# A change to a kernel

A Trainium2 kernel in Tile. Each change is traced through the code before it is run; then its result is given, and at the end why.

## The inputs

From the reference program:

~~~python
D_MODEL = 1024
BATCH = 1
SEQ = 512
DEPTH = 1
MIX_WIDTH = D_MODEL
DN_HEADS = 4
DN_HEAD_DIM = MIX_WIDTH // 2 // DN_HEADS
DN_WIDTH = DN_HEADS * DN_HEAD_DIM
CONV_WIDTH = 4
CHUNK = 64
POOL_WINDOWS = (2, 4, 8, 16)
POOL_GROUPS = len(POOL_WINDOWS)
POOL_WIDTH = MIX_WIDTH - DN_WIDTH
POOL_GROUP_DIM = POOL_WIDTH // POOL_GROUPS
IN_WIDTH = 4 * DN_WIDTH + 2 * DN_HEADS + POOL_WIDTH
PEER_HEADS = 8
N_KEYS = 128
N_EXPERTS = N_KEYS * N_KEYS
PEER_QUERY_DIM = 256
PEER_HALF = PEER_QUERY_DIM // 2
PEER_TOPK = 16
PEER_TOKEN_BLOCK = 128
EPS = 1e-6
N_MIXERS = 4
N_HEADS = 16
HEAD_DIM = D_MODEL // N_HEADS
SB_BLOCK = 128
GMLP_BLOCK = 128
GMLP_WIDTH = 2 * D_MODEL
GMLP_GROUPS = 8
CONV_WIDTH_2 = 3
BAND_CHUNKS = 8
REL_CLIP = 128
D_FF = -(-8 * D_MODEL // (3 * 256)) * 256
_drawn_inputs = setup_inputs
def setup_inputs(seed=0):
    out = dict(first_inputs(seed))
    for name, value in second_inputs(seed + 1).items():
        if name != "x":
            out[name + "_2"] = value
    return out
def setup_inputs(seed=0):
    import zlib
    import numpy as np
    out = dict(_drawn_inputs(seed))
    spreads = {}
    factors = {'dn_norm_w': 48.773,
     'pool_scale': 34.355,
     'norm_final_w': 22.349,
     'norm_ffn_w': 19.918,
     'ada_b_2': 13.255,
     'norm_g_2': 6.059}
    for name, (base, spread) in spreads.items():
        noise = np.random.default_rng([zlib.crc32(name.encode()), seed]).standard_normal(out[name].shape)
        drawn = base * np.exp(spread * noise) if base else spread * noise
        out[name] = __import__('jax').numpy.asarray(drawn.astype(out[name].dtype))
    for name, factor in factors.items():
        out[name] = (out[name] * factor).astype(out[name].dtype)
    return out
~~~

## The kernel

This version passes the check below. Parts that the changes do not touch are left out, as marked.

~~~python
import concourse.bass as bass
import concourse.tile as tile
from concourse import mybir
F32 = mybir.dt.float32
F32R = mybir.dt.float32r
BF16 = mybir.dt.bfloat16
I32 = mybir.dt.int32
U32 = mybir.dt.uint32
AF = mybir.ActivationFunctionType
OP = mybir.AluOpType
AX = mybir.AxisListType
PSUM = bass.MemoryType.PSUM
P = 128
ST = 512
NT = 4
D = 1024
KT = 8
H = 4
EPS = 1e-6
SPILL = 74
DT = ST - P
LOOK = 2
SPARSE_AHEAD = 4
ACT_BUFS = 4
FILL_QUERY = [0, 1, 1, 1, 1, 2, 1, 3]
FILL_DELTA = list(range(25, 34)) + list(range(37, 41))
PO = (3, 2, 1, 0)
PLAG = 2
STAG = 2
O_AHEAD = 2
SCALE_DVE = [(0, 1, 2, 3), (3,), (3,), (3,)]
DIAG = [(), (), (3,), (3,)]
LO_POOL = [(), (), ((0, 0), (0, 1)), ((0, 0), (0, 1), (1, 0), (1, 1))]
HEAD0, HEAD1, HEAD2, HEAD3 = (1, 2), (0, 1), (0, 1), (0, 1)
HEAD4 = (1,)
ATT_STEPS = (5, 11)
LEAD0 = 4
LEAD = [
    [(None, 0)], [(None, 1)], [(None, 2)], [],
    [(0, 0), (0, 1), (0, 2), (0, 3), (None, 3)], [(0, 4), (0, 5), (1, 0), (1, 1)], [(0, 6), (1, 2), (1, 3)],
    [(1, 4), (1, 5)], [(1, 6)],
]
ATT_ABS = [(0,), (1,)]
ADA_DELTA = 30
FILL_DECODE = 3
FILL_GATES = 2
REST = 208
GBUFS = 3
GQ = 2
NEG = -1e30
CONSTS = ["ident", "iota", "ones", "revcum"]
LEVELS = [1, 2, 4, 8, 16, 32]
def host_consts(np):
    i = np.arange(P)[:, None]
    j = np.arange(P)[None, :]
    same = (i // 64) == (j // 64)
    c = {}
    c["ident"] = i == j
    c["iota"] = np.broadcast_to(j, (P, P))
    c["ones"] = np.ones((P, P))
    c["tri"] = same & (i <= j)
    c["blk"] = same
    c["negmask"] = np.where(same & (i <= j), 0.0, NEG)
    c["revcum"] = np.where(i >= j, -1.0, 0.0)
    cols = [c[n] for n in CONSTS]
    masks = [c["tri"], c["blk"], c["negmask"]]
    for s in LEVELS:
        m = (i // (2 * s) == j // (2 * s)) & ((i // s) % 2 == 1) & ((j // s) % 2 == 0)
        masks.append(m.T)
    for s in LEVELS[1:5]:
        m = (i // (2 * s) == j // (2 * s)) & ((i // s) % 2 == 1) & ((j // s) % 2 == 0)
        masks.append(m)
    f = lambda x: np.ascontiguousarray(np.concatenate([np.asarray(a, np.float32) for a in x], 1))
    t = np.arange(16)[None, :] + 1
    w = np.array([2, 4, 8, 16])[:, None]
    cnt = (1.0 / np.minimum(t, w)).astype(np.float32).reshape(1, 64)
    return f(cols), f(masks), np.ascontiguousarray(np.broadcast_to(cnt, (P, 64)))
def host_layout(np, a):
    cc = np.ascontiguousarray
    def wform(w):
        k, n = w.shape
        return cc(w.reshape(KT, P, n // P, P).transpose(2, 1, 0, 3).reshape(n // P, P, D))
    def tform(w):
        k, n = w.shape
        return cc(w.reshape(4, 2, P, n // ST, ST).transpose(3, 0, 2, 1, 4).reshape(-1, P, D))
    def cols(v):
        return v.reshape(-1, P).T
    w_in = a["w_in"][0]
    f_in = a["ffn_w_in_2"][0]
# ... lines 90 to 121 left out
class Net:
    def __init__(self, tc, d, out, taps=None):
        self.tc, self.nc, self.d, self.out = tc, tc.nc, d, out
        self.taps = taps or {}
        self.n = 0
    def t(self, pool, shape, dt=F32, tag=None, bufs=None):
        self.n += 1
        kw = {}
        if tag:
            kw["tag"] = tag
        if bufs:
            kw["bufs"] = bufs
        return pool.tile(shape, dt, name=f"{tag or 't'}_{self.n}", **kw)
    def tap(self, name, ap, sl=None):
        if name in self.taps:
            dst = self.taps[name] if sl is None else self.taps[name][sl]
            self.nc.sync.dma_start(dst, ap)
    def sb(self, name, space=None, bufs=1, **kw):
        if space is not None:
            kw["space"] = space
        if space != bass.MemoryType.DRAM:
            kw["reuse_waits"] = "tile"
        return self.tc.tile_pool(name=name, bufs=bufs, **kw)
    def bank(self):
        return self.t(self.ps, [P, ST], tag="bank")
    def exp_ln_table(self, after):
        with self.tc.issue_after(after.ins):
            return self.nc.scalar.preload_act_table_set("natural_log_exp_and_others")
    def split(self, src, tag="w", lo_engine=None, hi_engine=None):
# ... lines 151 to 154 left out
        raw = self.t(self.wp, [P, D], tag="raw", bufs=self.raw_bufs)
        nc.sync.dma_start(raw, src)
        if tag == "w" and self.wq is None:
            tag = "u"
        pool = self.wq if tag == "w" else self.wp
# ... lines 160 to 167 left out
    def split_early(self, *srcs):
        for src in srcs:
            self.early[src.tensor.name, src.offset] = self.split(src)
    def mm3(self, ps, l, r, start, stop):
        nc = self.nc
        nc.tensor.matmul(ps, l[0], r[0], start=start, stop=False)
        nc.tensor.matmul(ps, l[0], r[1], start=False, stop=False)
        nc.tensor.matmul(ps, l[1], r[0], start=False, stop=stop)
    def wform(self, src, act, lo_engine=None, cols=slice(0, ST), tag="w"):
        key = (src.tensor.name, src.offset)
        if key in self.begun:
            w, ps, cols = self.begun.pop(key)
        else:
            w, ps = self.split(src, tag, lo_engine), self.bank()
            if cols.stop < ST:
                self.begun[key] = w, ps, slice(cols.stop, ST)
        for k in range(KT):
            self.mm3(ps[:, cols], (w[0][:, k * P:(k + 1) * P], w[1][:, k * P:(k + 1) * P]),
                     (act[0][:, k, cols], act[1][:, k, cols]), k == 0, k == KT - 1)
        return ps
    def head(self, src, act, lo_engine=None, tag="w"):
        self.wform(src, act, lo_engine, slice(0, ST // 2), tag)
    def tform(self, src, base, act, dh, done, lo_engine=None):
        lead = self.lead.pop((src.tensor.name, dh), None)
        ws, banks = lead or ([self.split(src[base + 4 * dh + c], "u", lo_engine) for c in range(4)], [])
        for T in range(NT):
            led = T < len(banks)
            ps = banks[T] if led else self.bank()
            for k in range(KT - 1 if led else 0, KT):
                self.tform_mm(ps, ws, act, T, k)
            done(T, ps)
    def tform_mm(self, ps, ws, act, T, k):
        w = ws[k // 2]
        cs = slice((k % 2) * ST, (k % 2 + 1) * ST)
        self.mm3(ps, (act[0][:, k, T * P:(T + 1) * P], act[1][:, k, T * P:(T + 1) * P]),
                 (w[0][:, cs], w[1][:, cs]), k == 0, k == KT - 1)
    def tform_lead(self, src, act, plan):
        nc, ws, banks = self.nc, [], []
        self.lead[src.tensor.name, 0] = ws, banks
        for step in plan:
            for T, k in step:
                if T is None:
                    ws.append(self.split(src[k], "u" if k < 3 else "w", nc.gpsimd))
                    continue
                if k == 0:
                    banks.append(self.bank())
                self.tform_mm(banks[T], ws, act, T, k)
            yield
    def rstd(self, pool, ss, width, n):
        nc = self.nc
        ms = self.t(pool, [P, n], tag=f"ms{n}", bufs=2)
        r = self.t(pool, [P, n], tag=f"rs{n}", bufs=2)
        nc.vector.tensor_scalar(ms, ss, 1.0 / width, EPS, OP.mult, OP.add)
        nc.gpsimd.tensor_tensor(r, ms, self.nhalf.to_broadcast([P, n]), op=OP.pow)
        return r
    def half_ms(self, src, junk, ms=None):
        nc = self.nc
        ss = self.t(self.cp, [P, 1], tag="ss", bufs=4)
        nc.scalar.activation(junk, src, AF.Square, accum_out=ss)
        out = self.t(self.cp, [P, 1], tag="msh", bufs=8)
        nc.vector.tensor_scalar(out, ss, 1.0 / D, EPS if ms is None else ms, OP.mult, OP.add)
        return out
    def row_rstd(self, x, T, junk):
        nc, ms = self.nc, None
        if T < NT - 1:
            ss = self.t(self.cp, [P, 1], tag="ss", bufs=4)
            nc.scalar.activation(junk, x[:, T, :], AF.Square, accum_out=ss)
            return self.rstd(self.cp, ss, D, 1)
        for dh in range(2):
            cs = slice(dh * ST, (dh + 1) * ST)
            ms = self.half_ms(x[:, T, cs], junk[:, cs], ms)
        return self.ms_rstd(ms)
    def ms_rstd(self, ms):
        nc = self.nc
        r = self.t(self.cp, [P, 1], tag="rs1", bufs=2)
        nc.gpsimd.tensor_tensor(r, ms, self.nhalf, op=OP.pow)
        return r
    def norm_begin(self):
        return (self.t(self.ap, [P, KT, ST], F32R, tag="actT_h"), self.t(self.ap, [P, KT, ST], F32R, tag="actT_l"))
# ... lines 247 to 281 left out
    def build(self, stop=None):
# ... lines 283 to 286 left out
        with self.sb("cp") as cp, self.sb("wp") as wp, self.sb("dp", bass.MemoryType.DRAM) as dp, \
                self.sb("ps", PSUM, bufs=8) as ps:
# ... lines 289 to 309 left out
            qk = self.tc.alloc_tile_pool(name="qk", bufs=1, side="right", reuse_waits="tile")
            with self.sb("mp") as self.mp:
                halves = self.mixer1(qk)
                with self.sb("wq") as self.wq, self.sb("ap") as self.ap:
# ... lines 314 to 319 left out
    def mixer1(self, qk):
# ... lines 321 to 343 left out
        with self.sb("ap1") as self.ap:
# ... lines 345 to 355 left out
            with self.sb("pa") as pa:
# ... lines 357 to 359 left out
                def gate_products():
                    psb = self.bank()
                    for k in range(KT):
                        for part in ((0, 1) if k == 0 else (1, 0)):
                            n = 8 if part else 16
                            nc.tensor.matmul(psb[0:n, :], wb[:, k, 0:n], hT[part][:, k, :], start=k + part == 0,
                                             stop=k == KT - 1 and not part, skip_group_check=True)
                    baT = self.t(pa, [P, ST + 3], tag="cv", bufs=2)[0:16, 0:ST]
                    nc.vector.tensor_copy(baT, psb[0:16, :])
# ... lines 369 to 374 left out
                def gates():
                    bcol = lambda a, b: dnrow[:, None, a:b].to_broadcast([P, NT, b - a])
                    nc.scalar.activation(beta, ba[:, :, 0:4], AF.Exp, scale=-1.0)
                    nc.vector.tensor_scalar(beta, beta, 1.0, None, OP.add)
                    nc.vector.reciprocal(beta, beta)
                    z = col("gz")
                    nc.vector.tensor_tensor(z, ba[:, :, 4:8], bcol(132, 136), op=OP.add)
                    nc.vector.scalar_tensor_tensor(tmp, z, -1.0, z, op0=OP.mult, op1=OP.min)
                    nc.scalar.activation(tmp, tmp, AF.Exp)
                    nc.scalar.activation(tmp, tmp, AF.Ln, bias=1.0)
                    nc.vector.scalar_tensor_tensor(tmp, z, 0.0, tmp, op0=OP.max, op1=OP.add)
                    ea = self.t(pa, [P, 4], tag="ea")
                    nc.scalar.activation(ea, dnrow[:, 128:132], AF.Exp)
                    nc.vector.scalar_tensor_tensor(g, tmp, -1.0, ea[:, None, :].to_broadcast([P, NT, H]),
                                                   op0=OP.mult, op1=OP.mult)
                    psg = self.bank()
                    gf = g.rearrange("p a b -> p (a b)")
                    nc.tensor.matmul(psg[:, 0:16], self.tri, gf, start=True, stop=True)
                    nc.tensor.matmul(psg[:, 16:32], self.blk, gf, start=True, stop=True)
                    fl = lambda a: a.rearrange("p a b -> p (a b)")
                    nc.vector.tensor_copy(fl(gc), psg[:, 0:16])
                    nc.vector.tensor_tensor(fl(egl), psg[:, 16:32], fl(gc), op=OP.subtract)
                    nc.scalar.activation(egl, egl, AF.Exp)
                    nc.scalar.activation(egc, gc, AF.Exp)
                    nc.vector.tensor_tensor(begc, beta, egc, op=OP.mult)
                def conv(ct, dst):
                    pm = self.wform(d["w_qkvp"][ct], hT, nc.gpsimd)
                    cv = self.t(pa, [P, ST + 3], tag="cv", bufs=2)
                    nc.gpsimd.memset(cv[:, 0:3], 0.0)
                    nc.scalar.activation(cv[:, 3:], pm, AF.Copy)
                    y = self.t(pa, [P, ST], tag="cy", bufs=2)
                    nc.vector.tensor_scalar(y, cv[:, 0:ST], convw[:, 4 * ct:4 * ct + 1], None, OP.mult)
                    for i in range(1, 4):
                        nc.vector.scalar_tensor_tensor(y, cv[:, i:i + ST], convw[:, 4 * ct + i:4 * ct + i + 1], y,
                                                       op0=OP.mult, op1=OP.add)
                    return nc.scalar.activation(dst, y, AF.Silu)
# ... lines 411 to 443 left out
                def z_products(c):
                    w = self.split(d["w_z"][c], "u", nc.gpsimd)
                    for T in range(NT):
                        if c == 0:
                            zbanks.append(self.bank())
                        for k in (2 * c, 2 * c + 1):
                            cs = slice((k % 2) * ST, (k % 2 + 1) * ST)
                            self.mm3(zbanks[T], (hT[0][:, k, T * P:(T + 1) * P], hT[1][:, k, T * P:(T + 1) * P]),
                                     (w[0][:, cs], w[1][:, cs]), k == 0, k == KT - 1)
                        if c == 3:
                            nc.scalar.activation(zs[:, T, :], zbanks[T], AF.Copy)
                def pool_branch(gi, wdw):
                    pm = self.wform(d["w_qkvp"][12 + gi], hT, nc.gpsimd if gi < 2 else nc.vector)
                    Z = 16
                    pv = self.t(pa, [P, Z + ST], tag="pv", bufs=1)
                    sa = self.t(pa, [P, Z + ST], tag="sa", bufs=1)
                    sbb = self.t(pa, [P, Z + ST], tag="sbb", bufs=1)
                    for q in (pv, sa, sbb):
                        nc.gpsimd.memset(q[:, 0:Z], 0.0)
                    nc.scalar.activation(pv[:, Z:], pm, AF.Copy)
                    cur, nxt = pv, sa
                    sh = 1
# ... lines 466 to 475 left out
                def pool_mix(gi, pd):
                    pp = self.bank()
                    nc.tensor.matmul(pp, wpool[:, gi, :], pd, start=True, stop=True)
                    sc = small[:, 40 + gi:41 + gi]
                    nc.scalar.activation(ph[:, gi, :], pp, AF.Copy, scale=sc)
                    nc.vector.scalar_tensor_tensor(pl[:, gi, :], pp, sc, ph[:, gi, :].bitcast(F32),
                                                   op0=OP.mult, op1=OP.subtract)
                def values(h):
                    pv = self.bank()
                    for T in range(NT):
                        nc.tensor.transpose(pv[:, T * P:(T + 1) * P], vs[h][:, T * P:(T + 1) * P], self.ident)
                    nc.vector.tensor_tensor(vb[:, :, h, :], pv.rearrange("p (a b) -> p a b", a=NT),
                                            beta[:, :, h:h + 1].to_broadcast([P, NT, P]), op=OP.mult)
# ... lines 489 to 513 left out
        with self.sb("gd") as gd:
            ada, self.ada_pool = self.ada(), gd
            self.ada_steps = lambda n: [next(ada, None) for _ in range(n)]
            self.delta(gd, qT, kT, vb, zs, dnrow, oh, ol, beta, g, gc, egc, begc, egl, masks, self.pool_out(ph, pl, oh, ol))
        return oh, ol
    def pool_out(self, ph, pl, oh, ol):
        ws = self.ahead
        for T in range(NT):
            for dh in range(2):
                self.mix_acc(ws, (ph, pl), T, dh)
                yield
        self.ahead = [self.split(self.d["w_out"][k], "u", self.nc.gpsimd if k % 2 else None) for k in range(4)]
        yield
        for T in range(O_AHEAD):
            for dh in range(2):
                self.mix_acc(self.ahead, (oh, ol), T, dh)
                yield
    def mix_acc(self, ws, act, T, dh):
        ts = slice(T * P, (T + 1) * P)
        self.out_acc(ws, lambda k: (act[0][:, k, ts], act[1][:, k, ts]), T, 4, halves=(dh,))
# ... lines 534 to 550 left out
    def out_acc(self, ws, act, T, n, dst=None, first=False, halves=(0, 1)):
        nc = self.nc
        for dh in halves:
            ps = self.bank()
            for k in range(n):
                self.mm3(ps, act(k), (ws[k][0][:, dh * ST:(dh + 1) * ST], ws[k][1][:, dh * ST:(dh + 1) * ST]),
                         k == 0, k == n - 1)
            xs = (self.x if dst is None else dst)[:, T, dh * ST:(dh + 1) * ST]
            if first:
                nc.scalar.activation(xs, ps, AF.Copy)
            else:
                nc.vector.tensor_tensor(xs, xs, ps, op=OP.add)
    def delta(self, gd, qT, kT, vb, zs, dnrow, oh, ol, beta, g, gc, egc, begc, egl, masks, filler):
# ... lines 564 to 570 left out
        def heads(ps, l, r):
            for h in range(H):
                nc.tensor.matmul(ps[:, h * P:(h + 1) * P], l(h), r(h), start=True, stop=True)
        def prep(T):
# ... lines 575 to 581 left out
            heads(pqk, lambda h: kT[:, h, ts], lambda h: qT[:, h, ts])
            yield
            kb = big("kb", 1)
            nc.vector.tensor_tensor(kb, kT[:, :, ts], b4(pb), op=OP.mult)
# ... lines 586 to 588 left out
            nc.scalar.activation(de, de, AF.Exp)
            yield
            pkk = self.bank()
            heads(pkk, lambda h: kT[:, h, ts], lambda h: kb[:, h, :])
# ... lines 593 to 601 left out
            nc.gpsimd.tensor_tensor(qd, qd, eg, op=OP.mult)
            yield
            dt_ = big("dt", 3)
            dd = big("dd", 3)
# ... lines 606 to 610 left out
            nc.scalar.activation(dd, b4(pd), AF.Copy)
            yield
            for lv in range(1, 6):
                p1 = self.bank()
                heads(p1, lambda h: nat[:, h, :], lambda h: dd[:, h, :])
                x1 = big("x1", 3)
                nc.scalar.activation(x1, b4(p1), AF.Copy)
                yield
                if lv < 5:
                    p2 = self.bank()
# ... lines 621 to 624 left out
                nc.vector.copy_predicated(dt_, mask(lv), b4(p3))
                yield
            pk = self.bank()
            for h in range(H):
# ... lines 629 to 641 left out
            prepared[T] = (wv, kc, qd, at, kd, el)
            yield
        def scan(T):
            wv, kc, qd, at, kd, el = prepared[T]
            S = state["S"]
            po = self.bank()
            vn = big("vn", 1)
            for c in range(2):
# ... lines 650 to 652 left out
                else:
                    pv = self.bank()
                    heads(pv[r], lambda h: kc[:, h, r], lambda h: S[:, h, :])
                    nc.vector.tensor_tensor(vn[r], wv[r], b4(pv)[r], op=OP.subtract)
                last = T == NT - 1 and c == 1
                if not last:
                    S2 = big("S")
                    if S is not None:
                        nc.vector.tensor_tensor(S2, S, el[:, :, c:c + 1].to_broadcast([P, H, P]), op=OP.mult)
                yield
                if not last:
                    pkv = self.bank()
# ... lines 665 to 674 left out
                S = None if last else S2
                yield
            state["S"] = S
            state["po", T] = po
        def finish(T):
# ... lines 680 to 694 left out
            nc.vector.tensor_tensor(o, o, b4(zs[:, T, :]), op=OP.mult)
            yield
            pt = self.bank()
            for h in range(H):
# ... lines 699 to 701 left out
            nc.vector.tensor_tensor(ol[:, :, ts], b4(pt), oh[:, :, ts].bitcast(F32), op=OP.subtract)
            yield
        def together(*gens):
            live, n = list(gens), 0
            while live:
                n += 1
                if n in FILL_DELTA:
                    next(filler, None)
                if n <= ADA_DELTA:
                    self.ada_steps(1)
                for gen in list(live):
                    if next(gen, self) is self:
                        live.remove(gen)
        def lane(first):
            for _ in range(STAG * first):
                yield
            for T in range(first, NT, 3):
                yield from prep(T)
        def scans():
            for T in range(NT):
                while T not in prepared:
                    yield
                yield from scan(T)
                yield from finish(T)
        together(scans(), lane(0), lane(1), lane(2))
        for _ in filler:
            pass
    def peer(self, xT, stop=None):
        nc, d = self.nc, self.d
        nb = DT // 32
        G_d = self.t(self.dp, [nb, P, P, 32], tag="gates")
        act_d = self.t(self.dp, [SPILL, P, DT], tag="acts")
        with self.sb("pact") as pact:
            ns = -(-SPILL // 4)
            spilled, direct, order, stored = list(range(ns)), list(range(ns, 32)), [], {}
            for i, grp in enumerate(direct):
                order.append(grp)
                order += spilled[len(order) - i - 1:ns * (i + 1) // len(direct)]
            def spill():
                for n, j in enumerate(range(SPILL)):
                    stored[j] = n
                    lo = nc.gpsimd if n < sum(FILL_QUERY) else nc.vector
                    nc.sync.dma_start(act_d[n], self.down(pact, j, xT, lo))
                    yield
            filler = spill()
            self.fill = lambda n: [next(filler, None) for _ in range(n)]
            self.sparse_begin(pact)
            sparse = self.sparse()
            self.sparse_steps = lambda n: [next(sparse, None) for _ in range(n)]
            with self.sb("pi") as pi:
                self.topk(pi, xT, stop)
                self.gates(pi, G_d)
            self.fill(SPILL)
            with self.sb("pm") as pm:
                self.sparse_pool = pm, ("su",), 6
                acc = {(T, dh): self.bank() for T in range(1, NT) for dh in range(2)}
                tiles = [j for grp in order for j in range(4 * grp, 4 * grp + 4)]
                made, G, done = {}, None, 0
                def up(j, T, k, dh):
                    (ah, al), w = made[j]
                    ts, cs = slice((T - 1) * P, T * P), slice(dh * ST, (dh + 1) * ST)
                    self.mm3(acc[T, dh], (ah[:, ts], al[:, ts]), (w[0][:, cs], w[1][:, cs]),
                             k == 0, k == len(tiles) - 1)
                for n in range(len(tiles) + LOOK):
                    if n < len(tiles):
                        j = tiles[n]
                        if n % 4 == 0:
                            G = self.t(pm, [P, nb, 4, 32], tag="G", bufs=2)
                            nc.sync.dma_start(G, G_d[:, :, j:j + 4, :].rearrange("b p j t -> p b j t"))
                        if j in stored:
                            a = self.t(pact, [P, DT], tag="act", bufs=ACT_BUFS)
                            nc.sync.dma_start(a, act_d[stored[j]])
                        else:
                            a = self.down(pact, j, xT, nc.gpsimd)
                        ah = self.t(pm, [P, DT], F32R, tag="ah", bufs=4)
                        al = self.t(pm, [P, DT], F32R, tag="al", bufs=4)
                        av = a.rearrange("p (b t) -> p b t", b=nb)
                        nc.vector.tensor_tensor(av, av, G[:, :, j % 4, :], op=OP.mult)
                        nc.scalar.activation(ah, a, AF.Copy)
                        last = nc.vector.tensor_sub(al, a, ah.bitcast(F32))
                        made[j] = (ah, al), self.split(d["e_up"][j], "u")
                        with self.tc.issue_after(last.ins):
                            self.sparse_steps((n + 1) * REST // 126 - done)
                        done = (n + 1) * REST // 126
                    if n == len(tiles) - 1:
                        self.sparse_steps(2 * P + 2)
                        fin = self.t(pm, [P, D], tag="fin", bufs=1)
                        nc.scalar.dma_start(fin, d["rows"][0:1, :].to_broadcast([P, D]))
                        self.hT, rest = self.norm_begin(), []
                        rest.append(self.final_norm(0, fin))
                    if LOOK <= n < len(tiles) - 4 + LOOK:
                        for T in range(1, NT):
                            for dh in range(2):
                                up(tiles[n - LOOK], T, n - LOOK, dh)
                self.split_early(d["w_qk2"][0], d["w_qk2"][8])
                for T in range(1, NT):
                    for dh in range(2):
                        for k in range(len(tiles) - 4, len(tiles)):
                            up(tiles[k], T, k, dh)
                        xs = self.x[:, T, dh * ST:(dh + 1) * ST]
                        nc.vector.tensor_tensor(xs, xs, acc[T, dh], op=OP.add)
                    if T > 1:
                        rest[T - 2]()
                    rest.append(self.final_norm(T, fin))
                for n in range(2):
                    if n in HEAD2:
                        self.head(d["w_qk2"][8 * n], self.hT)
                    rest[2 + n]()
    def sparse_begin(self, pact):
        nc, d = self.nc, self.d
        self.xs = self.t(pact, [P, D], tag="xs")
        w, junk = [self.t(self.wp, [P, D], tag="raw", bufs=self.raw_bufs) for _ in range(2)]
        nc.scalar.dma_start(w, d["rows"][9:10, :].to_broadcast([P, D]))
        r = self.row_rstd(self.x, 0, junk)
        nc.vector.scalar_tensor_tensor(self.xs, self.x[:, 0, :], r, w, op0=OP.mult, op1=OP.mult)
        self.rows_of = self.t(pact, [P, P], I32, tag="rows_of")
        self.own_gate = self.t(pact, [P, P], tag="own_gate")
        self.own_act = self.t(pact, [P, P], tag="own_act")
        self.sparse_pool = self.wp, ("uh", "ul"), self.w_bufs["u"]
    def sparse(self):
        nc, d = self.nc, self.d
        down, up = d["e_rows"], d["e_up"].rearrange("a b e -> (a b) e")
        ahead = []
        def fetch(n):
            if n < 2 * P:
                pool, tags, bufs = self.sparse_pool
                t = self.t(pool, [P, D], tag=tags[n % len(tags)], bufs=bufs)
                nc.gpsimd.indirect_dma_start(
                    out=t, out_offset=None, in_=down if n < P else up,
                    in_offset=bass.IndirectOffsetOnAxis(ap=self.rows_of[:, n % P:n % P + 1], axis=0))
                ahead.append(t)
        x0, act = self.x[:, 0, :], self.own_act
        for n in range(2 * P):
# ... lines 835 to 847 left out
            fetch(n + SPARSE_AHEAD)
            yield
    def final_norm(self, T, fin):
        nc, x = self.nc, self.x
        self.tap("x2", x[:, T, :], (slice(None), T))
        j = self.t(self.wp, [P, D], tag="raw", bufs=self.raw_bufs)
        r = self.row_rstd(x, T, j)
        nc.vector.scalar_tensor_tensor(x[:, T, :], x[:, T, :], r, fin, op0=OP.mult, op1=OP.mult)
        nc.sync.dma_start(self.x_d[T], x[:, T, :])
        self.tap("x3", x[:, T, :], (slice(None), T))
        return self.norm_tile(self.hT, T, self.mod["sc_m"], self.mod["sh_m"], 2)
    def down(self, pm, j, xT, lo_engine=None):
        nc = self.nc
        ps = self.wform(self.d["e_down"][j], xT, lo_engine, slice(P, ST))
        a = self.t(pm, [P, DT], tag="act", bufs=ACT_BUFS)
        nc.scalar.activation(a, ps[:, P:ST], AF.Gelu)
        return a
    def top16(self, pool, vals, idx, src, n):
        nc = self.nc
        nc.vector.max(out=vals[:, 0:8], in_=src)
        nc.vector.max_index(out=idx[:, 0:8], in_max=vals[:, 0:8], in_values=src)
        rest = self.t(pool, [P, n], tag=f"rest{n}", bufs=2)
        nc.vector.match_replace(out=rest, in_to_replace=vals[:, 0:8], in_values=src, imm_value=-3.0e38)
        nc.vector.max(out=vals[:, 8:16], in_=rest)
        nc.vector.max_index(out=idx[:, 8:16], in_max=vals[:, 8:16], in_values=rest)
    def topk(self, pi, xT, stop):
# ... lines 874 to 878 left out
        with self.sb("pk") as pk:
            sk = self.t(pk, [P, 16, P], tag="sk")
            nc.scalar.dma_start(sk, d["sub_keys"])
            V = self.t(pk, [P, NT, 16, 16], tag="V")
            I = self.t(pk, [P, NT, 16, 16], U32, tag="I")
            TV = self.t(pk, [P, NT, 8, 16], tag="TV")
            TI = self.t(pk, [P, NT, 8, 16], U32, tag="TI")
            queries = {}
            def query(c):
                pm = self.wform(d["w_query"][c], xT, nc.gpsimd)
                queries[c] = self.t(pk, [P, ST], tag="q", bufs=2)
                nc.scalar.activation(queries[c], pm, AF.Copy)
            query(0)
            for h in range(8):
                for p in range(2):
# ... lines 894 to 901 left out
                    S = self.t(pk, [P, NT, P], tag="S", bufs=2)
                    nc.scalar.activation(S, pss.rearrange("p (a b) -> p a b", a=NT), AF.Copy)
                    for T in range(NT):
                        self.top16(pk, V[:, T, c, :], I[:, T, c, :], S[:, T, :], P)
                self.fill(FILL_QUERY[h])
                if h % 2 == 0:
                    continue
                C = self.t(pk, [P, NT, 2, 53], tag="C", bufs=2)
# ... lines 910 to 928 left out
            n_pos = NT * 8 * 16
            pos, pa, pb, st, su = (self.t(pk, [P, n_pos], BF16, tag=k) for k in ("pos", "pa", "pb", "st", "su"))
            nc.vector.tensor_copy(pos, TI.rearrange("p a b c -> p (a b c)"))
            starts = [16, 24, 29, 33, 36, 39, 42, 45]
# ... lines 933 to 935 left out
            for s in starts:
                nc.vector.tensor_scalar(st, pos, float(s), None, OP.is_ge)
                nc.vector.tensor_scalar(su, pos, float(s), float(s - prev), OP.is_ge, OP.mult)
                nc.vector.tensor_tensor(pa, pa, st, op=OP.add)
                nc.vector.tensor_tensor(pb, pb, su, op=OP.subtract)
                prev = s
            for T in range(NT):
# ... lines 943 to 978 left out
    def gates(self, pi, G_d):
        nc = self.nc
        i1T, i2T, gT = self.sel
        n = GQ
        with self.sb("pg") as pg:
            keys = self.t(pg, [P, P, 2], BF16, tag="keys")
            nc.vector.tensor_copy(keys, self.iota.unsqueeze(2).to_broadcast([P, P, 2]))
            i1b, i2b = (self.t(pg, [P, DT], BF16, tag=k) for k in ("i1b", "i2b"))
            nc.vector.tensor_copy(i1b, i1T)
            nc.vector.tensor_copy(i2b, i2T)
            parts = [self.t(pg, [P, DT], BF16, tag=f"g{k}") for k in range(3)]
            for k in range(3):
                nc.vector.tensor_copy(parts[k], gT)
                if k < 2:
                    nc.vector.tensor_tensor(gT, gT, parts[k], op=OP.subtract)
            m = 2 * n
            kb = keys[:, None].to_broadcast([P, m, P, 2])
            for tb in range(DT // 32):
                stg = self.t(pg, [P, P, 32], tag="stg", bufs=2)
                for q in range(0, 8, n):
                    t0 = tb * 32 + q * 4
                    bc = lambda a: a[:, t0:t0 + 4 * n].rearrange("p (q t) -> p q t", t=2).unsqueeze(2).to_broadcast([P, m, P, 2])
                    A = self.t(pg, [P, m, P, 2], BF16, tag="A", bufs=GBUFS)
                    E = self.t(pg, [P, m, P, 2], BF16, tag="E", bufs=2)
                    B = self.t(pg, [P, 3, m, P, 2], BF16, tag="B", bufs=GBUFS)
                    nc.vector.tensor_tensor(A, kb, bc(i1b), op=OP.is_equal)
                    nc.vector.tensor_tensor(E, kb, bc(i2b), op=OP.is_equal)
                    for k in range(3):
                        made = nc.vector.tensor_tensor(B[:, k], E, bc(parts[k]), op=OP.mult)
                    for j in range(n):
                        ps = self.bank()
                        for t in range(4):
                            for k in range(3):
                                nc.tensor.matmul(ps[:, t * P:(t + 1) * P], A[:, 2 * j + t // 2, :, t % 2],
                                                 B[:, k, 2 * j + t // 2, :, t % 2],
                                                 start=k == 0, stop=k == 2)
                        src, dst = ps.rearrange("p (t e) -> p e t", t=4), stg[:, :, (q + j) * 4:(q + j) * 4 + 4]
                        if (tb * 8 + q + j) % FILL_GATES == 1:
                            self.fill(1)
                        nc.scalar.activation(dst, src, AF.Copy)
                    with self.tc.issue_after(made.ins):
                        self.sparse_steps(1)
                nc.sync.dma_start(G_d[tb], stg)
    def ada(self):
        nc, d = self.nc, self.d
        cp, sc = self.mp, self.silu_c
        raw_tile = lambda dt=F32: self.t(self.wp, [P, D], dt, tag="raw", bufs=self.raw_bufs)
        self.mod = {}
        ones = self.t(cp, [P, P], F32R, tag="ones_r")
        nc.gpsimd.tensor_copy(ones, self.ones)
        for seg, name in enumerate(("sh_m", "sc_m", "gt_m", "sh_f", "sc_f", "gt_f")):
            acc = self.t(self.ada_pool, [P, D], tag="ada_acc", bufs=1)
            for k in range(KT):
                raw = raw_tile()
                nc.sync.dma_start(raw, d["ada_w"][seg, k])
                nc.scalar.activation(raw if k else acc, raw, AF.Copy, scale=sc[:, k:k + 1])
                if k:
                    nc.gpsimd.tensor_tensor(acc, acc, raw, op=OP.add)
                yield
            gate = name[0] == "g"
            row = raw_tile() if name != "gt_f" else self.t(self.ada_pool, [P, D], tag="gate")
            nc.sync.dma_start(row, d["rows"][3 + seg:4 + seg, :].to_broadcast([P, D]))
            hi, lo = raw_tile(F32R), raw_tile(F32R)
            nc.scalar.activation(hi, acc, AF.Copy)
            nc.gpsimd.tensor_tensor(lo, acc, hi.bitcast(F32), op=OP.subtract)
            for dh in range(2):
                ps = self.bank()
                cs = slice(dh * ST, (dh + 1) * ST)
                nc.tensor.matmul(ps, ones, hi[:, cs], start=True, stop=False)
                nc.tensor.matmul(ps, ones, lo[:, cs], start=False, stop=True)
                nc.vector.tensor_tensor(row[:, cs], row[:, cs], ps, op=OP.add)
            yield
            if gate:
                g = raw_tile()
                n = 1 if name == "gt_m" else 2
                nc.sync.dma_start(g, d["rows"][n:n + 1, :].to_broadcast([P, D]))
                nc.gpsimd.tensor_tensor(row, row, g, op=OP.mult)
                self.mod[name] = row
                if name == "gt_m":
                    self.mod[name] = self.t(self.dp, [P, D], tag=name)
                    nc.sync.dma_start(self.mod[name], row)
            else:
                c = self.t(cp, [P, KT], tag=name)
                r3 = row.rearrange("p (k e) -> p k e", k=KT)
                nc.gpsimd.tensor_tensor(r3, r3, self.ident[:, None, :].to_broadcast([P, KT, P]), op=OP.mult)
                nc.vector.tensor_reduce(c, r3, axis=AX.X, op=OP.add)
                if name[1] == "c":
                    o = 16 if name == "sc_m" else 24
                    nc.vector.scalar_tensor_tensor(c, c, 1.0, self.small[:, o:o + 8], op0=OP.add, op1=OP.mult)
                self.mod[name] = c
            yield
    def add_normed(self, yg, T, r):
        n = 1 if T < NT - 1 else 2
        for i in range(n):
            cs = slice(i * D // n, (i + 1) * D // n)
            self.nc.vector.scalar_tensor_tensor(self.x[:, T, cs], yg[:, cs], r, self.x[:, T, cs],
                                                op0=OP.mult, op1=OP.add)
            yield cs
    def block2(self):
        nc, d, x = self.nc, self.d, self.x
        po = self.tc.alloc_tile_pool(name="po", bufs=1, reuse_waits="tile")
        oT = [self.t(po, [P, KT, ST], F32R, tag=k) for k in ("oT_h", "oT_l")]
        self.attention(self.hT, oT, self.tform_lead(d["w_o2"], oT, LEAD))
        for T in range(NT):
            nc.sync.dma_start(x[:, T, :], self.x_d[T])
        with self.sb("py") as py:
            y = self.t(py, [P, NT, D], tag="y")
            gate = self.t(py, [P, D], tag="gate")
            nc.sync.dma_start(gate, self.mod["gt_m"])
            junk = self.t(py, [P, ST], tag="junk")
            rest, first = [], []
            def gated(T, dh, ps):
                cs = slice(dh * ST, (dh + 1) * ST)
                nc.vector.tensor_tensor(y[:, T, cs], ps, gate[:, cs], op=OP.mult)
                return self.half_ms(ps, junk, first[T] if dh else None)
            def done(T, ps):
                r = self.ms_rstd(gated(T, 1, ps))
                if T > 1:
                    rest[T - 2]()
                for _ in self.add_normed(y[:, T, :], T, r):
                    pass
                self.tap("x4", x[:, T, :], (slice(None), T))
                rest.append(self.norm_tile(hT, T, self.mod["sc_f"], self.mod["sh_f"], 3))
# ... lines 1102 to 1112 left out
        with self.sb("pz") as pz:
            y = self.t(pz, [P, NT, D], tag="y")
            self.ada_pool = pz
            for f0, n in ((0, 2), (2, 4), (6, 4), (10, 4), (14, 4), (18, 4)):
                sh = self.t(pz, [P, 4, ST], F32R, tag="sh", bufs=2)
                sl = self.t(pz, [P, 4, ST], F32R, tag="sl", bufs=2)
                ws = []
                for i in range(n):
# ... lines 1121 to 1125 left out
                    nc.vector.tensor_tensor(sg, sg, pu, op=OP.mult)
                    nc.scalar.activation(sh[:, i, :], sg, AF.Copy)
                    nc.vector.tensor_sub(sl[:, i, :], sg, sh[:, i, :].bitcast(F32))
                    ws.append(self.split(d["f_out"][f], "u"))
                self.ada_steps(3)
                for T in range(NT):
                    ts = slice(T * P, (T + 1) * P)
                    self.out_acc(ws, lambda k: (sh[:, k, ts], sl[:, k, ts]), T, n, y, f0 == 0)
            self.tap("y2", y)
            gate = self.mod["gt_f"]
            for T in range(NT):
                yg, junk = [self.t(self.wp, [P, D], tag="raw", bufs=self.raw_bufs) for _ in range(2)]
                for cs in [slice(0, D)] if T < NT - 1 else [slice(0, ST), slice(ST, D)]:
                    nc.vector.tensor_tensor(yg[:, cs], y[:, T, cs], gate[:, cs], op=OP.mult)
                for cs in self.add_normed(yg, T, self.row_rstd(y, T, junk)):
                    nc.sync.dma_start(self.out[:, T, cs], x[:, T, cs])
    ROWS = (slice(0, 64), slice(64, 128))
    UNITS = ((2, 3), (1,), (0,))
    def attention(self, hT, oT, lead):
        nc, d = self.nc, self.d
        with self.sb("pq") as pq:
            v = self.t(pq, [P, NT, D], tag="v2")
            identb = self.t(pq, [P, P], BF16, tag="identb")
            nc.vector.tensor_copy(identb, self.ident)
            maskb = self.t(pq, [P, P], BF16, tag="maskb")
            nc.vector.tensor_scalar(maskb, self.revcum, -NEG, None, OP.mult)
            nones_r = self.t(pq, [P, P], F32R, tag="nones_r")
            nc.vector.tensor_scalar(nones_r, self.ones, -1.0, None, OP.mult)
            nones = nones_r.bitcast(F32)
            revcum_r = self.t(pq, [P, P], F32R, tag="revcum_r")
            nc.vector.tensor_copy(revcum_r, self.revcum)
            qls = [self.t(pq, [P, 2, ST], F32R, tag=f"ql{i}") for i in range(2)]
            for i, r in enumerate(self.ROWS):
                for q in qls:
                    nc.gpsimd.memset(q[self.ROWS[1 - i], i, :].bitcast(F32), 0.0)
            self.att = dict(pool=pq, qls=qls, hT=hT, v=v, oT=oT, identb=identb, maskb=maskb, nones=nones,
                            nones_r=nones_r, revcum_r=revcum_r, slot=0, aslot=0)
            for _ in self.att_project(0):
                pass
            evac = []
            for dh in range(2):
                self.tform(d["w_v2"], 0, hT, dh, lambda T, ps: evac.append(nc.scalar.activation(
                    v[:, T, dh * ST:(dh + 1) * ST], ps, AF.Copy)))
            self.exp_ln_table(evac[-1])
            units = [(c, u) for c in range(KT) for u in self.UNITS]
            self.ada_pool = pq
            for n in range(len(units) + 2):
                self.ada_steps(1 if 1 <= n < 21 else 0)
                if n < len(units):
                    c, u = units[n]
                    if u == self.UNITS[0]:
                        project = self.att_project(c + 1) if c + 1 < KT else iter(())
                    self.att_scores(c, u)
                    next(project, None)
                if n >= len(units) - 3 - LEAD0:
                    next(lead, None)
                if 0 <= n - 1 < len(units):
                    self.att_weights(*units[n - 1])
                if 0 <= n - 2 < len(units):
                    self.att_values(*units[n - 2])
    def att_project(self, c):
        nc, A = self.nc, self.att
        steps = 0
        for o in (0, 8):
            src = self.d["w_qk2"][o + c]
            if c == 0:
                ps = self.wform(src, A["hT"])
            else:
                w, ps = self.split(src, "w", nc.gpsimd, nc.vector), self.bank()
                for k in range(KT):
                    ks = slice(k * P, (k + 1) * P)
                    self.mm3(ps, (w[0][:, ks], w[1][:, ks]), (A["hT"][0][:, k, :], A["hT"][1][:, k, :]),
                             k == 0, k == KT - 1)
                    steps += 1
                    if steps in ATT_STEPS:
                        yield
            if o == 0:
                qA = self.t(self.wp, [P, 2, ST], F32R, tag="ul", bufs=self.w_bufs["u"])
                ql = A["qls"][c % 2]
                for i, r in enumerate(self.ROWS):
                    nc.scalar.activation(qA[r, i, :], ps[r], AF.Copy, scale=0.125)
                    nc.vector.scalar_tensor_tensor(ql[r, i, :], ps[r], 0.125, qA[r, i, :].bitcast(F32),
                                                   op0=OP.mult, op1=OP.subtract)
                    nc.vector.tensor_copy(qA[self.ROWS[1 - i], i, :], qA[r, i, :])
            else:
                kA = self.t(self.wp, [P, 2, ST], F32R, tag="uh", bufs=self.w_bufs["u"])
                for i, r in enumerate(self.ROWS):
                    nc.scalar.activation(kA[r, i, :], ps[r], AF.Copy)
                    nc.vector.tensor_tensor(kA[self.ROWS[1 - i], i, :], ps[r], kA[r, i, :].bitcast(F32), op=OP.subtract)
        A["qk", c] = qA, ql, kA
        yield
    def att_mm(self, o, l, r, start, stop):
        self.nc.tensor.matmul(o, l, r, start=start, stop=stop, skip_group_check=True)
    @staticmethod
    def att_width(unit):
        return 512 if unit == (0,) else 384
    def att_split(self, src, tag, bufs):
        nc, pool, n = self.nc, self.att["pool"], src.shape[2]
        shape = [P, 2, ST if tag == "sp" else n]
        h = self.t(pool, shape, F32R, tag=tag + "h", bufs=bufs)
        l = self.t(pool, shape, F32R, tag=tag + "l", bufs=bufs)
        if tag == "sp":
            nc.scalar.activation(h[:, :, 0:n], src, AF.Copy)
        else:
            nc.gpsimd.tensor_copy(h[:, :, 0:n], src)
        nc.vector.tensor_tensor(l[:, :, 0:n], src, h[:, :, 0:n].bitcast(F32), op=OP.subtract)
        return h[:, :, 0:n], l[:, :, 0:n]
    def att_scores(self, c, unit):
        nc, A, mm = self.nc, self.att, self.att_mm
        W = self.att_width(unit)
        qA, ql, kA = A["qk", c]
        banks = [self.bank() for _ in range(2)]
        at = {3: (0, 256), 2: (256, 256), 1: (0, 128), 0: (0, 0)}
# ... lines 1239 to 1275 left out
    def att_weights(self, c, unit):
        nc, A, mm = self.nc, self.att, self.att_mm
        z, sp, parts, later = A[c, unit]
        W = self.att_width(unit)
# ... lines 1280 to 1291 left out
    def att_values(self, c, unit):
# ... lines 1293 to 1298 left out
        for sb in unit:
            cs = {3: slice(0, 128), 2: slice(128, 384), 1: slice(0, 384), 0: slice(0, ST)}[sb]
            for i in range(2):
                h = 2 * c + i
                mm(po[self.ROWS[i], sb * P:], A["v"][:, sb, h * 64:(h + 1) * 64], a[:, i, cs],
                   first and sb == unit[0], last)
        if last:
            oh, ol = A["oT"]
            nc.scalar.activation(oh[:, c, :], po, AF.Copy)
            nc.vector.tensor_sub(ol[:, c, :], po, oh[:, c, :].bitcast(F32))
def kernel(**inputs):
# ... lines 1310 to 1316 left out
    for name, v in packed.items():
        arrays[f"in_{name}_dram"] = v
        dram[name] = nc.dram_tensor(f"in_{name}_dram", v.shape, mybir.dt.from_np(v.dtype), kind="ExternalInput").ap()
    out = nc.dram_tensor("out_0_dram", (P, NT, D), F32, kind="ExternalOutput").ap()
# ... lines 1321 to 1326 left out
~~~

## The check

Each version is built for the chip and then run in the instruction-level simulator with its race detector on. The run must end, and the outputs must be finite and agree with the reference within bounds. A version can fail by a data race, a semaphore race, a deadlock, NaN or inf, wrong values, a read of memory that it has not written, or a refusal by the build. The simulator fills memory that was never written with NaN and refuses most reads of bytes that still belong to an earlier tile. Tile gives a tile its slot at its first write; tiles of one tag take their slots in the order in which the code first writes them, while other ready work may be reordered; a deadlock over slots is found when the kernel is built.

## Change 1, to the kernel above

~~~diff
--- before.py
+++ after.py
@@ -22,7 +22,7 @@
 LOOK = 2
 SPARSE_AHEAD = 4
 ACT_BUFS = 4
-FILL_QUERY = [0, 1, 1, 1, 1, 2, 1, 3]
+FILL_QUERY = [0, 1, 1, 1, 1, 1, 1, 5]
 FILL_DELTA = list(range(25, 34)) + list(range(37, 41))
 PO = (3, 2, 1, 0)
 PLAG = 2
@@ -41,7 +41,7 @@
     [(1, 4), (1, 5)], [(1, 6)],
 ]
 ATT_ABS = [(0,), (1,)]
-ADA_DELTA = 30
+ADA_DELTA = 33
 FILL_DECODE = 3
 FILL_GATES = 2
 REST = 208
@@ -753,7 +753,7 @@
                 self.gates(pi, G_d)
             self.fill(SPILL)
             with self.sb("pm") as pm:
-                self.sparse_pool = pm, ("su",), 6
+                self.sparse_pool, self.ada_pool = (pm, ("su",), 6), pm
                 acc = {(T, dh): self.bank() for T in range(1, NT) for dh in range(2)}
                 tiles = [j for grp in order for j in range(4 * grp, 4 * grp + 4)]
                 made, G, done = {}, None, 0
@@ -765,6 +765,8 @@
                 for n in range(len(tiles) + LOOK):
                     if n < len(tiles):
                         j = tiles[n]
+                        if n % 4 == 2 and n < 92:
+                            self.ada_steps(1)
                         if n % 4 == 0:
                             G = self.t(pm, [P, nb, 4, 32], tag="G", bufs=2)
                             nc.sync.dma_start(G, G_d[:, :, j:j + 4, :].rearrange("b p j t -> p b j t"))
@@ -1041,6 +1043,7 @@
             hi, lo = raw_tile(F32R), raw_tile(F32R)
             nc.scalar.activation(hi, acc, AF.Copy)
             nc.gpsimd.tensor_tensor(lo, acc, hi.bitcast(F32), op=OP.subtract)
+            yield
             for dh in range(2):
                 ps = self.bank()
                 cs = slice(dh * ST, (dh + 1) * ST)
@@ -1168,9 +1171,7 @@
                     v[:, T, dh * ST:(dh + 1) * ST], ps, AF.Copy)))
             self.exp_ln_table(evac[-1])
             units = [(c, u) for c in range(KT) for u in self.UNITS]
-            self.ada_pool = pq
             for n in range(len(units) + 2):
-                self.ada_steps(1 if 1 <= n < 21 else 0)
                 if n < len(units):
                     c, u = units[n]
                     if u == self.UNITS[0]:
~~~

### Trace

1. The hunks in order.
- `FILL_QUERY` still sums to 10; one spill moves from head 5 to head 7.
- `ADA_DELTA` goes 30 → 33.
- `self.ada_pool` becomes `pm` in `peer`.
- The tile loop gains `if n % 4 == 2 and n < 92: self.ada_steps(1)`. It touches tags `ada_acc` (in `pm`), `raw` (in `wp`), `bank`, and the `c` columns in `mp`.
- `ada` gains a `yield` between the `lo` subtract and the two matmul pairs.
- `attention` loses `self.ada_pool = pq` and its 20 steps.

2. `FILL_QUERY`: old 0+1+1+1+1+2+1+3 = 10, new 0+1+1+1+1+1+1+5 = 10. `n < sum(FILL_QUERY)` picks the same engine for each spill, and `self.fill(SPILL)` drains the rest. Nothing is lost.

3. Yields per segment in `ada`. Before: 8 for `k`, 1 after the products, 1 at the end, so 10. The passing schedule was 30 (segments 0 to 2), 20 in attention (n = 1..20, segments 3 and 4), then `gt_f` entirely under `self.ada_pool = pz`. After: 8+1+1+1 = 11.

4. Does `together` really reach n = 33? The printed yields of `prep` alone give at least 15 (five levels with at least two each, plus five others). `lane(0)` runs T=0 and T=3, at least 30; scan of T=3 adds 4 and finish 2. At least 36 turns exist, so 33 steps run: segments 0, 1, 2 exactly. `sh_m`, `sc_m`, `gt_m` are therefore complete before `final_norm` reads `sc_m` and `sh_m`.

5. PSUM in the tile loop. `acc` takes six of eight `bank` buffers, first written at n = 2 by `up`; `down` and the ada products share the other two. Each product bank is read at once by the VectorE add into `row`, so it is released without needing an `acc` bank. No bank is held across a yield.

6. `raw` across the new yield: `row`, `hi`, `lo` stay live over four trips that each call `split`. Is there another slot? `raw_bufs` is set in a left-out line, so this stays open; a value of three or fewer would make the next `raw` wait on matmuls issued later.

7. Steps in the tile loop. `ns` = 19, `direct` has 13 groups, so `tiles` has 128 entries and n runs well past 92. The trigger fires at n = 2, 6, 10, ..., 86, 90. The count is (90−2)/4+1 = 23. Segments 3 and 4 need 2×11 = 22.
- n = 2: step 1, `sh_f`, k = 0.
- n = 42: step 11, end of `sh_f`.
- n = 46: step 12, `sc_f`, k = 0.
- n = 86: step 22, end of `sc_f`.
- n = 90: step 23, `gt_f`, k = 0.

8. What does step 23 leave behind? It runs `acc = self.t(self.ada_pool, [P, D], tag="ada_acc", bufs=1)` with `ada_pool` = `pm`, then `nc.scalar.activation(raw if k else acc, raw, ...)`, and stops at the yield. The `with self.sb("pm") as pm` block then ends. No step runs until block 2's `self.ada_steps(3)`. Setting `self.ada_pool = pz` there affects only new tiles; the generator's local `acc` still names the `pm` tile. Its next use is `nc.gpsimd.tensor_tensor(acc, acc, raw, op=OP.add)` for k = 1.

9. What stands on those bytes meanwhile? `po`, `pq`, `py` and `pz` are opened after `pm` closes, and SBUF pools use `reuse_waits="tile"`, so a new tile over `acc`'s bytes waits for that tile's release, which depends on all its accessors. The last accessors are the `hi` and `lo` lines of `gt_f` inside `pz`. Those need `raw` tiles, first written in code order after every attention `raw`. Attention's splits feed matmuls working with `pq` and `po` tiles, and block 2's results go through `py`. A tile over `acc` thus waits for work that sits behind that tile's own users: a cycle. The exact addresses are not printed; if the builder instead freed `acc` at the close, the k = 1 add would read another tile's bytes.

10. Remaining places. The final `row` for `gt_f` is taken from `pz` at its own time, and 18 steps there cover the 10 left. `sh_f` and `sc_f` columns live in `mp`, which the old attention steps also used afterwards. The removed attention steps leave no printed read without a writer. The total for `pm` with 4 KiB more is not formed here.

11. Weighing: the one-step excess at n = 90 is certain on every schedule, because it is a Python count. It carries an `ada_acc` tile out of its pool. The likeliest first symptom is a slot cycle found at the build; a read of foreign bytes or a builder refusal is second. The `raw` question of step 6 would also point to a deadlock. The forecast is failure by deadlock.

Verdict before the run: it deadlocks (chance of passing: 8 in 100).

### Result

The version deadlocked.

~~~text
DeadlockException: Deadlock detected!
Tile uh_2877_16038 (needed by I-16040, InstActivation from kernel.py::165) is waiting for a slot of tag 'uh' of pool 'wp' (bufs=4); all of that tag's slots are held by uh_2850_15885, uh_2868_16020, uh_2871_16026, uh_2874_16032.
Tile wh_2925_16365 (needed by I-16367, InstTensorCopy from kernel.py::163) is waiting for a slot of tag 'wh' of pool 'wq' (bufs=2); all of that tag's slots are held by wh_2892_16184, wh_2905_16249.
Tile raw_2970_16637 (needed by I-16638, InstDMACopy from kernel.py::156) is waiting for a slot of tag 'raw' of pool 'wp' (bufs=4); all of that tag's slots are held by raw_2876_16036, raw_2924_16363, raw_2937_16440, raw_2957_16560.
Tile bank_2882_16120 (needed by I-16121, InstMatmult from kernel.py::173) is waiting for a slot of tag 'bank' of pool 'ps' (bufs=8); all of that tag's slots are held by bank_2830_15715, bank_2863_15914, bank_2864_15940, bank_2865_15966, bank_2866_15992, bank_2879_16042, bank_2880_16068, bank_2881_16094.
If the tiles on a line above must be live at the same time, raise bufs= for their tag or give some of them another tag.
  line 1322, in kernel: with tile.TileContext(nc, schedule_with_timeline_sim=True) as tc:
~~~

## Trying a fix

Steps 7 to 9 found this: step 23 at n = 90 leaves `acc` in `pm` with its remaining users in `pz`. Tiles `bank_2863` to `bank_2866` fit the first `w_v2` round; their copies into `v` likely wait on those bytes, so `bank_2882` and `uh_2877` starve.

~~~diff
--- before.py
+++ after.py
@@ -766,5 +766,5 @@
                     if n < len(tiles):
                         j = tiles[n]
-                        if n % 4 == 2 and n < 92:
+                        if n % 4 == 2 and n < 90:
                             self.ada_steps(1)
                         if n % 4 == 0:
~~~

The trigger now fires at n = 2 to 86, 22 times, exactly segments 3 and 4, so `gt_f` takes `acc` from `pz`, where 18 steps cover its 11. No `ada_acc` outlives its pool. New risk: `hi` and `lo` of `gt_f` now hold two of four `raw` slots across one feed-forward group, leaving two for its splits, which should suffice. The message shows nothing stuck before attention; later code is untested, so a hidden second fault remains possible. Chance of passing: 86 in 100.

The patched version passed the check.

The pass, which was not a run on a chip, confirms that the 23rd step was the fault; it does not confirm that `v` lay on those bytes, a guess the try marks as likely. "The message shows nothing stuck before attention" reads too much: the message lists only slot waits. The patch cures the fault and gives up only the early start of `gt_f`; the added `yield`, the moved steps and `ADA_DELTA` stay.

## Why change 1 failed

The deciding rule is that a tile's bytes stay held until its last accessor, wherever its pool closes; it comes from Tile's release behaviour. Before the change, attention's 20 steps were two whole segments of 10, so `gt_f` took its `ada_acc` from `pz` and no accumulator outlived its pool.

On a chip. The build stops while the instructions are being ordered, so no program exists and nothing reaches a chip.

The trace in hindsight. Steps 7 and 8 decided it. Steps 1 and 2 are false on `FILL_QUERY`: the new list sums to 11, not 10, because head 7 gains two spills where head 5 loses one, so the spill at n = 10 moves from VectorE to GpSimd. The patched version keeps that list, so it is not the cause.

Step 6 rested on the left-out `raw_bufs`. The message gives bufs=4 for `raw`, so `row`, `hi` and `lo` leave one slot, and the patched version keeps that `yield` and passes; the doubt is closed as a deadlock. Step 9 guessed at addresses; the message does not name the tile on `acc`'s bytes, though the held banks fit its account. Its alternative, bytes freed at the close, did not occur first. Step 10 left the `pm` total open; the patched version allocates `ada_acc` there too, and passes.

To carry over. When generator steps that allocate from a switchable pool are moved into a loop, count the loop's firings against the yields per segment, including added yields, and check whether the generator stops with a live tile of a pool that closes before its next step; if it does, nothing that must run before that tile's last use may need a new tile on its bytes.
